# A change to a kernel

A Trainium2 kernel in Tile for eight cores. Each change is traced through the code before it is run; then its result is given, and at the end why.

## The inputs

From the reference program:

~~~python
D_MODEL = 1024
BATCH = 1
SEQ = 512
DEPTH = 1
DA_HEADS = 4
DA_QK_DIM = 64
DA_V_DIM = 2 * DA_QK_DIM
SB_HEADS = 8
SB_DIM = 64
DIL_PAIRS = ((128, 1), (512, 4), (2048, 16))
DIL_GROUPS = len(DIL_PAIRS)
DIL_HEADS_PER_GROUP = 4
DIL_HEADS = DIL_GROUPS * DIL_HEADS_PER_GROUP
DIL_DIM = 128
N_BRANCHES = 3
Q_BLOCK = 128
D_FF = 4 * D_MODEL
PLE_DIM = 256
REL_BUCKETS = 32
REL_MAX_DIST = 2048
BIAS_HEADS = DA_HEADS + DIL_HEADS
DEEPNORM_ALPHA = (2 * DEPTH) ** 0.25
DEEPNORM_BETA = (8 * DEPTH) ** -0.25
LN_EPS = 1e-5
RMS_EPS = 1e-5
IN_SIZES = (
    DA_HEADS * 2 * DA_QK_DIM, DA_HEADS * 2 * DA_QK_DIM, DA_HEADS * DA_V_DIM,
    SB_HEADS * SB_DIM, SB_HEADS * SB_DIM, SB_HEADS * SB_DIM,
    DIL_HEADS * DIL_DIM, DIL_HEADS * DIL_DIM, DIL_HEADS * DIL_DIM,
    N_BRANCHES * D_MODEL,
)
VALUE_SLOTS = (2, 5, 8)
IN_COLS = sum(IN_SIZES)
DA_OUT = DA_HEADS * DA_V_DIM
SB_OUT = SB_HEADS * SB_DIM
DIL_OUT = DIL_HEADS_PER_GROUP * DIL_DIM
def setup_float32(seed: int = 0) -> dict:
    key = jax.random.key(0)
    ks = jax.random.split(key, 20)
    f32 = jnp.float32
    nrm = lambda k, shape, s: jax.random.normal(k, shape, f32) * s
    col_scale = jnp.concatenate([jnp.full((s,), DEEPNORM_BETA if idx in VALUE_SLOTS else 1.0, f32)
                                 for idx, s in enumerate(IN_SIZES)])
    return {
        "x": nrm(ks[0], (BATCH, SEQ, D_MODEL), 1.0),
        "p": nrm(ks[1], (DEPTH, BATCH, SEQ, PLE_DIM), 1.0),
        "w_in": nrm(ks[2], (DEPTH, D_MODEL, IN_COLS), D_MODEL ** -0.5) * col_scale,
        "da_lambda": nrm(ks[3], (DEPTH, 4, DA_QK_DIM), 0.1),
        "da_norm": 1.0 + nrm(ks[4], (DEPTH, DA_V_DIM), 0.02),
        "w_branch_da": nrm(ks[5], (DEPTH, DA_OUT, D_MODEL), DA_OUT ** -0.5),
        "w_branch_sb": nrm(ks[6], (DEPTH, SB_OUT, D_MODEL), SB_OUT ** -0.5),
        "w_branch_dil": nrm(ks[7], (DEPTH, DIL_OUT, D_MODEL), DIL_OUT ** -0.5),
        "w_out": nrm(ks[8], (DEPTH, D_MODEL, D_MODEL), D_MODEL ** -0.5 * DEEPNORM_BETA),
        "ln1_g": 1.0 + nrm(ks[9], (DEPTH, D_MODEL), 0.02),
        "ln1_b": nrm(ks[10], (DEPTH, D_MODEL), 0.02),
        "w_up": nrm(ks[11], (DEPTH, D_MODEL, D_FF), D_MODEL ** -0.5),
        "w_down": nrm(ks[12], (DEPTH, D_FF, D_MODEL), D_FF ** -0.5 * DEEPNORM_BETA),
        "w_ple_gate": nrm(ks[13], (DEPTH, D_MODEL, D_MODEL), D_MODEL ** -0.5),
        "w_ple": nrm(ks[14], (DEPTH, PLE_DIM, D_MODEL), PLE_DIM ** -0.5 * DEEPNORM_BETA),
        "ln2_g": 1.0 + nrm(ks[15], (DEPTH, D_MODEL), 0.02),
        "ln2_b": nrm(ks[16], (DEPTH, D_MODEL), 0.02),
        "rel_bias": nrm(ks[17], (REL_BUCKETS, BIAS_HEADS), 0.3),
    }
def setup_float32(seed=0):
    import zlib
    import numpy as np
    out = dict(_drawn_inputs(seed))
    spreads = {}
    factors = {'da_lambda': 8.0,
     'da_norm': 22.946,
     'ln1_g': 2.783,
     'ln1_b': 2.817,
     'ln2_g': 8.232,
     'ln2_b': 8.189,
     'w_branch_dil': 3.966}
    for name, (base, spread) in spreads.items():
        noise = np.random.default_rng([zlib.crc32(name.encode()), seed]).standard_normal(out[name].shape)
        drawn = base * np.exp(spread * noise) if base else spread * noise
        out[name] = __import__('jax').numpy.asarray(drawn.astype(out[name].dtype))
    for name, factor in factors.items():
        out[name] = (out[name] * factor).astype(out[name].dtype)
    return out
def setup_inputs():
    return {k: jnp.asarray(v).astype(jnp.bfloat16) for k, v in setup_float32(0).items()}
~~~

## The kernel

This version passes the check below. Parts that the changes do not touch are left out, as marked.

~~~python
import math
import ml_dtypes
import numpy as np
import concourse.bass as bass
from concourse import mybir
from concourse.replica_groups import get_cc_xor_peer_info
BF = mybir.dt.bfloat16
F32 = mybir.dt.float32
ACT = mybir.ActivationFunctionType
ALU = mybir.AluOpType
AX = mybir.AxisListType
ALPHA = 2.0 ** 0.25
NEG = -30000.0
LN_EPS = 1e-5
RMS_EPS = 1e-5
LAM_INIT = 0.8 - 0.6 * math.exp(0.0)
def input_shard_spec():
    c8 = ("core_a", "core_b", "hbm")
    return {
        "p": (None, None, c8, None),
        "w_up": (None, None, c8),
        "w_down": (None, c8, None),
    }
def _bucket(d):
    d = np.maximum(d, 0)
    lr = np.log(np.maximum(d, 1).astype(np.float32) / np.float32(16)) / np.float32(math.log(2048 / 16))
    large = 16 + (lr.astype(np.float32) * np.float32(16)).astype(np.int32)
    return np.where(d < 16, d, np.minimum(large, 31))
def _onehot(dist, valid):
    n = len(dist)
    oh = np.zeros((33, n), np.float32)
    b = np.where(valid, _bucket(dist), 32)
    oh[b, np.arange(n)] = 1.0
    return oh
def _consts():
# ... lines 36 to 39 left out
    mask = np.where(i[:, None] >= i[None, :], NEG, 0.0)
    c = np.concatenate([eye, flip, neg_l, mask], axis=1).astype(ml_dtypes.bfloat16)
    pair = np.where((i[:, None] % 32) == (i[None, :] % 32), 1.0 / 1024, 0.0).astype(np.float32)
    z = np.arange(770)
    d = 511 - z
    oh_da = _onehot(d, d >= 0)
    oh_g0 = _onehot(d, (d >= 0) & (d <= 128))
    oh_nat = np.stack([oh_da, oh_g0], axis=1).astype(ml_dtypes.bfloat16)
    z = np.arange(384)
    s = 255 - z
    oh_g1 = _onehot(2 * s, (s >= 0) & (s % 2 == 0))
    oh_g2 = _onehot(2 * s, (s >= 0) & (s % 8 == 0))
    oh_own = np.concatenate([oh_g1, oh_g2], axis=1).astype(ml_dtypes.bfloat16)
    return c, pair, oh_nat, oh_own
def kernel(tc, ins, outs):
# ... lines 55 to 64 left out
    with (
# ... lines 66 to 68 left out
        tc.psum_pool(name="ps1", bufs=2) as ps1,
        tc.psum_pool(name="ps2", bufs=1) as ps2,
        tc.tile_pool(name="dr", bufs=1, space=bass.MemoryType.DRAM) as dr,
    ):
        def bank(name, shape=(128, 512), dt=F32):
            return ps.tile(list(shape), dt, name=name, tag="pj")
        def small(name, shape=(128, 512), dt=F32):
            return ps1.tile(list(shape), dt, name=name, tag="sm")
        def wide(name):
            return ps2.tile([128, 512], F32, name=name + "a", tag="za"), ps2.tile([128, 1024], F32, name=name + "b", tag="zb")
        x_sb = sb.tile([128, 4, 1024], BF, name="x_sb", tag="B")
        cst = sb.tile([128, 8 * 128], BF, name="cst")
        eye, flip, neg_l, maskn, neg_1, meanm, eye_ah, eye_al = (cst[:, k * 128:(k + 1) * 128] for k in range(8))
        oho = sb.tile([33, 768], BF, name="oho")
        ohn = sb.tile([33, 2, 768], BF, name="ohn", tag="I")
        rbf = sb.tile([33, 16], BF, name="rbf")
        rb4 = sb.tile([33, 4, 4], BF, name="rb4")
        w_sb = sb.tile([128, 8, 3, 64], BF, name="w_sb", tag="H")
# ... lines 87 to 100 left out
        w_da = sb.tile([128, 2, 8, 128], BF, name="w_da", tag="D")
        w_dl = sb.tile([128, 4, 8, 128], BF, name="w_dl", tag="A")
# ... lines 103 to 116 left out
        w_gt = sb.tile([128, 8, 384], BF, name="w_gt", tag="E")
        sp.dma_start(out=w_gt[:], in_=wv[:, :, bass.ds(pid * 384 + 7680, 384)])
        sp.dma_start(out=w_da[:, 0], in_=wv[:, :, bass.ds(head * 128, 128)])
        w_x = [sb.tile([128, 2, 8, 128], BF, name=f"w_x{j}") for j in range(2)]
        wcv = w_in[0].rearrange("(k p) (c n) -> p c k n", p=128, n=512)
        def load_dl(s, g):
            sp.dma_start(out=w_dl[:, s * g], in_=wv[:, :, bass.ds(head * 128 + (3072 + s * 1536 + g * 512), 128)])
        epsc = sb.tile([128, 2], F32, name="epsc")
        pool_e.memset(epsc[:, 0:1], RMS_EPS)
        pool_e.memset(epsc[:, 1:2], LN_EPS)
        sel = sb.tile([2, 2], F32, name="sel")
        sel_d = nc.inline_tensor(np.array([[-1.0, 0.0], [0.0, 1.0]], np.float32), name="c_sel")
        sp.dma_start(out=sel[:], in_=sel_d[:, :])
        onef = sb.tile([1, 1], F32, name="onef")
        pool_e.memset(onef[:], 1.0)
        sb_src = sb.tile([128, 8, 64], BF, name="sb_src")
        sb_rec = sb.tile([128, 8, 64], BF, name="sb_rec")
        da_src = sb.tile([128, 8, 32], BF, name="da_src")
        da_rec = sb.tile([128, 8, 32], BF, name="da_rec")
        dl_src = sb.tile([128, 8, 32], BF, name="dl_src")
        dl_rec = sb.tile([128, 8, 32], BF, name="dl_rec")
        kvx = sb.tile([128, 2, 2, 512], BF, name="kvx")
        g_src = sb.tile([128, 8, 3, 64], BF, name="g_src")
        g_rec = sb.tile([128, 8, 3, 64], BF, name="g_rec")
        x1_src = sb.tile([128, 8, 64], BF, name="x1_src")
        y_all = sb.tile([128, 2, 8, 4, 64], BF, name="y_all")
        st_src = sb.tile([2, 64], BF, name="st_src")
        st_all = sb.tile([128, 8, 64], BF, name="st_all")
        pool_e.memset(st_all[:], 0.0)
        ln1z = sb.tile([128, 8, 128], BF, name="ln1z")
        pool_e.memset(ln1z[:], 0.0)
        c_rec = sb.tile([128, 2, 8, 256], BF, name="c_rec")
        o_src = sb.tile([128, 2, 256], BF, name="o_src")
        o_all = sb.tile([128, 2, 8, 256], BF, name="o_all")
        with tc.collective(
            replica_groups=groups,
            shared_outs=[kvx[:], w_x[0][:], w_x[1][:], sb_rec[:], da_rec[:], dl_rec[:], g_rec[:], y_all[:], st_all[0:2], c_rec[:], o_all[:]],
            sems=16,
        ) as cc:
            def a2a(k, dst, src, pat):
                inc = cc.remote_dma_broadcast_einops(dst, src, remote_sem=cc.sems[k], rearrange=pat)
                cc.wait_inc(cc.sems[k], inc, acquire=[dst])
            def ag(k, dst, src, pat):
                inc = cc.remote_dma_broadcast_einops(dst, src, remote_sem=cc.sems[k], repeat=pat)
                cc.wait_inc(cc.sems[k], inc, acquire=[dst])
            def proj(dst, w, rhs):
                for k in range(8):
                    pe.matmul(dst, lhsT=w[:, k], rhs=rhs[:, k, :], start=(k == 0), stop=(k == 7))
            def projv(dst, xs, lo, w):
                for k in range(8):
                    pe.matmul(dst, lhsT=xs[:, k, lo:lo + 128], rhs=w[:, k, :], start=(k == 0), stop=(k == 7))
            with tc.manual_schedule():
                wz = sb.tile([128, 512], BF, name="wz", tag="F2")
# ... lines 170 to 173 left out
                xT = sb.tile([128, 8, 512], BF, name="xT", tag="C")
                xw = sb.tile([128, 8, 256], BF, name="xw", tag="G")
                for t in range(4):
# ... lines 177 to 179 left out
                    dve.tensor_copy(xT[:, 0:4, t * 128:(t + 1) * 128], tp[:, 0:4, :])
                    act.copy(xT[:, 4:8, t * 128:(t + 1) * 128], tp[:, 4:8, :])
                    pool_e.tensor_copy(xw[:, :, t * 64:(t + 1) * 64], xT[:, :, bass.ds(ppar + t * 128, 64, step=2)])
                for n, w_ in enumerate((w_da[:, 1], w_dl[:, 3])):
                    b_ = bank(f"kv{n}")
                    proj(b_[:], w_, xT)
                    (dve.tensor_copy, act.copy)[n](kvx[:, 0, n], b_[:])
                for arm in tc.SwitchCoreId([mybir.EngineType.Pool]):
                    peer = get_cc_xor_peer_info(arm.logical, 1, node_id_4=arm.node_id_4)
                    cc.remote_dma(kvx[:, 1], kvx[:, 0], remote_sem=cc.sems[14], pid=peer.peer_pid, routing_id=peer.peer_routing_id, dma_engine_mask=peer.peer_dma_mask)
                    cc.wait_inc(cc.sems[14], bin(peer.peer_dma_mask).count("1"), acquire=[kvx[:, 1]])
                ln_s = sb.tile([4, 768], BF, name="ln_s", tag="F")
# ... lines 192 to 199 left out
                ln_d = dr.tile([4, 768], BF, name="ln_d")
# ... lines 201 to 205 left out
                tda = sb.tile([128, 512], BF, name="tda", tag="TD")
                tdl = sb.tile([128, 896], BF, name="tdl")
                sq = sb.tile([64, 512], BF, name="sq")
                sk = sb.tile([64, 512], BF, name="sk")
                sv = sb.tile([128, 4, 64], BF, name="sv")
# ... lines 211 to 226 left out
                w_o = sb.tile([128, 8, 1024], BF, name="w_o")
                wov = ins["w_out"][0].rearrange("(k p) n -> p k n", p=128)
                w_u = sb.tile([128, 8, 512], BF, name="w_u", tag="B")
                def load_br(b, nm):
                    t_ = w_br[b] = sb.tile([128, 4, 1024], BF, name=nm)
                    for k in range(4):
                        sp.dma_start(out=t_[:, k], in_=ins[nm][0].rearrange("(k p) n -> p k n", p=128)[:, k])
                load_br(0, "w_branch_sb")
                lam_t = sb.tile([128, 4, 64], BF, name="lam_t")
                sp.dma_start(out=lam_t[:].rearrange("p a b -> p (a b)"), in_=ins["da_lambda"][0:1].rearrange("o a b -> o (a b)").to_broadcast([128, 256]))
                ng_t = sb.tile([128, 1], BF, name="ng_t")
                with nc.allow_non_contiguous_dma(reason="tiny"):
                    sp.dma_start(out=ng_t[:], in_=ins["da_norm"][0:1, :].rearrange("o f -> f o"))
                p_t = sb.tile([64, 256], BF, name="p_t")
                sp.dma_start(out=p_t[:], in_=ins["p"][0, 0])
                ln1r = sb.tile([16, 128], BF, name="ln1r", tag="Z")
# ... lines 243 to 250 left out
                def gate(j):
                    gp = bank(f"gp{j}")
                    proj(gp[:], w_gt[:, :, j * 128:(j + 1) * 128], xT)
                    return gp
                def gate_act(j, gp):
                    ge = wk.tile([128, 512], F32, name="ge", tag="f32w")
                    act.activation(ge[:], gp[:], ACT.Exp, scale=-1.0)
                    act.activation(ge[:], ge[:], ACT.Ln, bias=1.0)
                    act.activation(g_src[:, :, j, :], ge[:].rearrange("p (s f) -> p s f", s=8), ACT.Exp, scale=-1.0)
                gate_act(0, gate(0))
                za, zb = wide("z")
                zoff = {0: 0, 1: 512, 3: 896, 2: 1024}
                def zslice(o_, n):
                    return za[:, o_:o_ + n] if o_ < 512 else zb[:, o_ - 512:o_ - 512 + n]
                for i in (0, 1, 3, 2):
                    o_, w_ = zoff[i], 512 - 128 * i
                    pe.matmul(zslice(o_, w_), lhsT=sk[:, i * 128:(i + 1) * 128], rhs=sq[:, i * 128:], start=(i != 3), stop=False, skip_group_check=True)
                    pe.matmul(zslice(o_, 128), lhsT=eye, rhs=maskn, start=False, stop=False, skip_group_check=True)
                zm = sb.tile([128, 1280], F32, name="zm", tag="J")
                spb = sb.tile([128, 1280], BF, name="spb")
                parts = (slice(0, 512), slice(512, 1280))
                zp = (za[:, :], zb[:, 0:768])
                for sl, z_ in zip(parts, zp):
                    dve.tensor_scalar_min(zm[:, sl], z_, 30.0)
# ... lines 275 to 280 left out
                for i in range(4):
                    for j in range(i, 4):
                        w_ = 512 - 128 * j
                        o_ = zoff[i] + (j - i) * 128
                        pe.matmul(zslice(o_, w_), lhsT=(neg_l if j == i else neg_1), rhs=spb[:, zoff[j]:zoff[j] + w_], start=False, stop=True, skip_group_check=True)
                aT = sb.tile([128, 1280], BF, name="aT")
                for sl, z_ in zip(parts, zp):
                    act.activation(aT[:, sl], z_, ACT.Exp)
                gate_act(2, gp2)
                dq = sb.tile([128, 256], BF, name="dq")
                dk = sb.tile([128, 2, 512], BF, name="dk")
                dv = sb.tile([128, 4, 128], BF, name="dv")
                lk0 = sb.tile([128, 512], BF, name="lk0")
                lv0 = sb.tile([128, 4, 128], BF, name="lv0")
                vt = sb.tile([128, 2, 512], BF, name="vt", tag="F2")
                xo = sb.tile([128, 8, 64], BF, name="xo")
# ... lines 297 to 317 left out
                for n, dst in enumerate((dv, lv0)):
                    vtp = bank(f"vtp{n}", (128, 4, 128), BF)
                    for t in range(4):
                        pe.transpose(vtp[:, t, :], vt[:, n, t * 128:(t + 1) * 128], eye)
                    (dve.tensor_copy, act.copy)[n](dst[:], vtp[:])
                so = small("so", (128, 4, 64))
                for t in range(4):
# ... lines 325 to 327 left out
                so2 = sb.tile([128, 4, 2, 64], BF, name="so2")
                dve.tensor_copy(so2[:, :, 0, :], so[:])
                act.copy(so2[:, :, 1, :], so[:])
                da_a, da_b = wide("das")
                dview = {(0, 0): (0, 256), (0, 1): (256, 256), (1, 0): (512, 512), (1, 1): (1024, 512)}
                dsl = {}
                for (qt, m), (o_, w_) in dview.items():
                    d_ = dsl[qt, m] = da_a[:, o_:o_ + w_] if qt == 0 else da_b[:, o_ - 512:o_ - 512 + w_]
                    pe.matmul(d_, lhsT=dq[:, qt * 128:(qt + 1) * 128], rhs=dk[:, m, :w_], start=True, stop=True)
                dmx = sb.tile([128, 4], F32, name="dmx")
                dsum = sb.tile([128, 4], F32, name="dsum")
                dpr = sb.tile([128, 1536], BF, name="dpr", tag="J2")
# ... lines 340 to 343 left out
                lq = sb.tile([128, 3, 256], BF, name="lq")
                lk = sb.tile([128, 2, 256], BF, name="lk")
                lv = sb.tile([128, 2, 2, 128], BF, name="lv")
                LS = 128 ** -0.5
                tdl0 = sb.tile([128, 512], BF, name="tdl0", tag="TD")
# ... lines 349 to 360 left out
                lm = sb.tile([128, 2, 64], F32, name="lm")
# ... lines 362 to 367 left out
                ln1 = sb.tile([128, 2, 8], BF, name="ln1")
# ... lines 369 to 371 left out
                ln1f = sb.tile([128, 8], F32, name="ln1f")
# ... lines 373 to 375 left out
                g1x = sb.tile([128, 2, 8, 64], BF, name="g1x", tag="I")
# ... lines 377 to 381 left out
                pT = sb.tile([128, 2, 64], BF, name="pT")
                dve.tensor_copy(pT[:], pT_p[:])
                ls_a, ls_b = wide("dls")
                lsx = (ls_a[:, 0:512], ls_b[:, 0:896])
                segs = [
# ... lines 387 to 397 left out
                lmx = sb.tile([128, 2], F32, name="lmx")
                lsum = sb.tile([128, 2], F32, name="lsum")
                lpr = sb.tile([128, 1408], BF, name="lpr", tag="J")
                dpt = sb.tile([128, 12, 128], BF, name="dpt", tag="PT")
                def dapt(n0, nb):
                    tps = small(f"dpt{n0}", (128, nb, 128), BF)
                    for n in range(nb):
                        pe.transpose(tps[:, n, :], dpr[:, (n0 + n) * 128:(n0 + n + 1) * 128], eye)
                    return tps
                lspan = ((0, 512), (512, 1408))
                def dil_max(qt):
                    dve.tensor_tensor_reduce(lsx[qt], lsx[qt], (tdl0[:], tdl[:])[qt], -1.0, 3.0e38, ALU.add, ALU.min, lmx[:, qt:qt + 1])
                def dil_exp(qt):
                    a, b = lspan[qt]
                    act.activation(lpr[:, a:b], lsx[qt], ACT.Exp, scale=-1.0, bias=lmx[:, qt:qt + 1], accum_out=lsum[:, qt:qt + 1])
                lms = sb.tile([128, 2], F32, name="lms")
                rl = sb.tile([128, 2], F32, name="rl")
                t0_, t1_ = dapt(0, 4), dapt(4, 8)
                dil_max(0)
                dil_exp(0)
                dil_max(1)
                act.copy(dpt[:, 0:4], t0_[:])
                dve.tensor_copy(dpt[:, 4:8], t1_[:, 0:4])
                dve.tensor_copy(dpt[:, 8:12], t1_[:, 4:8])
                dve.reduce_sum(lms[:], lm[:], axis=AX.X)
                dil_exp(1)
                act.activation(lms[:], lms[:], ACT.Exp)
                b_ = bank("lv12", (128, 2, 2, 128))
                for g in range(2):
                    for t in range(2):
                        projv(b_[:, g, t, :], xw, t * 128, w_x[g][:, 1])
                nlam = sb.tile([128, 1], F32, name="nlam")
                dve.tensor_tensor(nlam[:], lms[:, 1:2], lms[:, 0:1], ALU.subtract)
                dve.tensor_scalar_add(nlam[:], nlam[:], -LAM_INIT)
                ng = sb.tile([128, 1], F32, name="ng")
                dve.tensor_scalar_mul(ng[:], ng_t[:], 1.0 - LAM_INIT)
                r_ = sb.tile([128, 4], F32, name="r_")
                dve.reciprocal(r_[:], dsum[:])
                dve.tensor_scalar(r_[:, 1:4:2], r_[:, 1:4:2], nlam[:], None, ALU.mult)
                act.copy(lv[:], b_[:])
                dop = small("dop", (128, 2, 2, 128))
                for qt in range(2):
                    for m in range(2):
                        nb = 2 * (qt + 1)
                        n0 = (4 if qt else 0) + m * nb
                        for n in range(nb):
                            pe.matmul(dop[:, qt, m, :], lhsT=dpt[:, n0 + n, :], rhs=dv[:, n, :], start=(n == 0), stop=(n == nb - 1))
                t1 = sb.tile([128, 2, 128], F32, name="t1")
                of = sb.tile([128, 2, 128], F32, name="of")
                ss = sb.tile([128, 2], F32, name="ss")
                ob = sb.tile([128, 2, 128], BF, name="ob")
                def da_mix(qt):
                    dve.tensor_scalar(t1[:, qt], dop[:, qt, 1], r_[:, 2 * qt + 1:2 * qt + 2], None, ALU.mult)
                    dve.scalar_tensor_tensor(of[:, qt], dop[:, qt, 0], r_[:, 2 * qt:2 * qt + 1], t1[:, qt], ALU.mult, ALU.add)
                def da_sq(qt):
                    act.activation(t1[:, qt], of[:, qt], ACT.Square, accum_out=ss[:, qt:qt + 1])
                lpt = sb.tile([128, 11, 128], BF, name="lpt", tag="J2")
                def dilpt(n0, nb, pool):
                    tps = pool(f"lpt{n0}", (128, nb, 128), BF)
                    for n in range(nb):
                        pe.transpose(tps[:, n, :], lpr[:, (n0 + n) * 128:(n0 + n + 1) * 128], eye)
                    return tps
                tp0, tp4, tp8 = dilpt(0, 4, small), dilpt(4, 4, bank), dilpt(8, 3, bank)
                act.copy(lpt[:, 0:4], tp0[:])
                da_mix(0)
                dve.tensor_copy(lpt[:, 4:8], tp4[:])
                act.copy(lpt[:, 8:11], tp8[:])
                dve.reciprocal(rl[:], lsum[:])
                da_sq(0)
                uv_p, _ = wide("uv")
                def uvmm(ks):
                    for k in ks:
                        pe.matmul(uv_p[:], lhsT=ln1z[:, k], rhs=w_u[:, k, :], start=(k == 0), stop=(k == 7))
                da_mix(1)
                da_sq(1)
                uvmm(range(0, 2))
                act.activation(ss[:], ss[:], ACT.Ln, bias=epsc[:, 0:1], scale=1.0 / 128)
                act.activation(ss[:], ss[:], ACT.Exp, scale=-0.5)
                sbm = sb.tile([128, 4, 64], BF, name="sbm")
                rv = sb_rec[:].rearrange("p (k two) f -> p k two f", two=2)
                pool_e.tensor_copy(sbm[0:64], rv[0:64, :, 0, :])
                pool_e.tensor_copy(sbm[64:128], rv[64:128, :, 1, :])
                dar = da_rec[:].rearrange("p (h two) v -> p h v two", two=2)
                dlr = dl_rec[:].rearrange("p (h two) v -> p h v two", two=2)
                gv = g_rec[:].rearrange("p r j f -> p (r j) f")
                def bmm(b, eps, rhs_, js):
                    for j in js:
                        for k in range(4):
                            pe.matmul(eps[j // 4][:, j % 4, :], lhsT=w_br[b][:, k, j * 128:(j + 1) * 128], rhs=rhs_[:, k], start=(k == 0), stop=(k == 3))
                def branch(b, rhs_, js=range(8)):
                    if b == 0:
                        e_ = bank("ep0", (128, 8, 64))
                        eps = (e_[:, 0:4], e_[:, 4:8])
                    else:
                        eps = (bank(f"ep{b}a", (128, 4, 64))[:], small(f"ep{b}b", (128, 4, 64))[:])
                    mg = sb.tile([128, 8, 64], BF, name=f"mg{b}")
                    bmm(b, eps, rhs_, js)
                    return eps, mg, (1, 0, 2)[b] * 8
                def merge(eps, mg, gb, prev=None):
                    for hf in range(2):
                        hs = slice(hf * 4, hf * 4 + 4)
                        dve.tensor_tensor(mg[:, hs], eps[hf], gv[:, gb + hf * 4:gb + hf * 4 + 4], ALU.mult)
                        if prev is not None:
                            dve.tensor_tensor(mg[:, hs], mg[:, hs], prev[:, hs], ALU.add)
                    return mg
                def wout(mg, jh, kh):
                    for k in range(kh * 4, kh * 4 + 4):
                        for j in range(jh * 4, jh * 4 + 4):
                            pe.matmul(mps[jh][:, j % 4, :], lhsT=w_o[:, k, j * 128:(j + 1) * 128], rhs=mg[:, k, :], start=False, stop=k == 7, skip_group_check=True)
                vs = [lv0[:, 0], lv0[:, 1], lv[:, 0, 0], lv[:, 1, 0],
                      lv0[:, 1], lv0[:, 2], lv0[:, 3], lv[:, 0, 0], lv[:, 0, 1], lv[:, 1, 0], lv[:, 1, 1]]
                lo_ = small("lo", (128, 2, 128))
                for qt, (n0, nb) in enumerate(((0, 4), (4, 7))):
                    for n in range(nb):
                        pe.matmul(lo_[:, qt, :], lhsT=lpt[:, n0 + n, :], rhs=vs[n0 + n], start=(n == 0), stop=(n == nb - 1))
                obl = sb.tile([128, 2, 128], BF, name="obl")
                br0 = branch(0, sbm[:], range(4))
                for qt in range(2):
                    dve.tensor_scalar(obl[:, qt], lo_[:, qt], rl[:, qt:qt + 1], None, ALU.mult)
                pool_e.tensor_copy(w_o[0:1, 4:5, 0:1], obl[0:1, 1:2, 0:1].rearrange("p o f -> p f o"))
                for k in range(4, 5):
                    sp.dma_start(out=w_o[:, k], in_=wov[:, k])
                for qt in range(2):
                    act.mul(ob[:, qt], of[:, qt], ss[:, qt:qt + 1])
                ot = small("lot", (128, 256))
                for qt in range(2):
                    pe.matmul(ot[:, qt * 128:(qt + 1) * 128], lhsT=obl[:, qt], rhs=flip, start=True, stop=True)
                dve.tensor_copy(dl_src[:].rearrange("p a b -> p (a b)"), ot[:])
                a2a(2, dl_rec[:], dl_src[:], "R p S f -> S p R f")
                bmm(0, br0[0], sbm[:], range(4, 8))
                pool_e.tensor_copy(w_o[0:1, 5:8, 0:1], dl_src[0:1, 5:8, 0:1])
                for k in range(5, 8):
                    sp.dma_start(out=w_o[:, k], in_=wov[:, k])
                w_pl = sb.tile([128, 2, 1024], BF, name="w_pl")
                pool_e.tensor_copy(w_pl[0:1, 0:2, 0:1], dl_src[0:1, 0:2, 0:1])
                for k in range(2):
                    sp.dma_start(out=w_pl[:, k], in_=ins["w_ple"][0].rearrange("(k p) n -> p k n", p=128)[:, k])
                ot = small("dot", (128, 256))
                for qt in range(2):
                    pe.matmul(ot[:, qt * 128:(qt + 1) * 128], lhsT=ob[:, qt], rhs=flip, start=True, stop=True)
                act.mul(da_src[:].rearrange("p a b -> p (a b)"), ot[:], ng[:])
                uvmm(range(2, 5))
                a2a(1, da_rec[:], da_src[:], "R p S f -> S p R f")
                mg0 = merge(*br0)
                ln2 = sb.tile([128, 2, 256], BF, name="ln2")
                for qc in range(4):
                    for q, nm in enumerate(("ln2_g", "ln2_b")):
                        sp.dma_start(out=ln2[qc * 32:(qc + 1) * 32, q, :], in_=ins[nm][0:1, qc * 256:(qc + 1) * 256].to_broadcast([32, 256]))
                pair = sb.tile([128, 128], F32, name="pair")
                sp.dma_start(out=pair[:], in_=pair_d[:, :])
                w_us = sb.tile([128, 8, 512], BF, name="w_us", tag="C")
                for k in range(4):
                    act.mul(w_us[:, k], w_u[:, k], ln1f[:, k:k + 1])
                for k in range(4, 8):
                    dve.tensor_scalar(w_us[:, k], w_u[:, k], ln1f[:, k:k + 1], None, ALU.mult)
                def pquarter(dst, lhs, rhs, n, t, ks=None):
                    for k in ks or range(n):
                        for qc in range(4):
                            pe.matmul(dst[qc * 32:(qc + 1) * 32, t * 256:(t + 1) * 256], lhsT=lhs[:, k, t * 32:(t + 1) * 32], rhs=rhs[k][:, qc * 256:(qc + 1) * 256],
                                      start=(k == 0 and t == 0), stop=(k == n - 1), skip_group_check=True)
                br2 = branch(2, dlr)
                mg2 = merge(*br2, mg0)
                mg1 = merge(*branch(1, dar), mg2)
                mps = [bank(f"mp{h}", (128, 4, 64))[:] for h in range(2)]
                for k in range(8):
                    for e in (eye_ah, eye_al):
                        pe.matmul(mps[k // 4][:, k % 4, :], lhsT=e, rhs=xo[:, k, :], start=(k % 4 == 0 and e is eye_ah), stop=False, skip_group_check=True)
                uvmm(range(5, 8))
                uv = sb.tile([128, 512], BF, name="uv")
                act.copy(uv[:], uv_p[:])
                wout(mg1, 0, 0)
                wout(mg1, 0, 1)
                wout(mg1, 1, 0)
                wout(mg1, 1, 1)
                pw = sb.tile([128, 512], BF, name="pw", tag="H")
                y3 = sb.tile([128, 3, 8, 64], BF, name="y3", tag="F2")
                y1, dd, dsq = (y3[:, q] for q in range(3))
                dve.tensor_copy(y1[:, 0:4], mps[0])
                act.copy(y1[:, 4:8], mps[1])
                for hf in range(2):
                    hs = slice(hf * 4, hf * 4 + 4)
                    ag(4 + hf, y_all[:, hf].rearrange("p r k f -> p r (k f)"), y1[:, hs].rearrange("p k f -> p (k f)"), "R p f -> S p R f")
                oza, ozb = wide("oz")
                mu_p = oza[:, 0:64]
                va_p = ozb[:, 0:64]
                for k in range(8):
                    pe.matmul(mu_p, lhsT=meanm, rhs=y1[:, k, :], start=(k == 0), stop=(k == 7))
                for hf in range(2):
                    hs = slice(hf * 4, hf * 4 + 4)
                    dve.tensor_tensor(dd[:, hs], y1[:, hs], mu_p.unsqueeze(1).to_broadcast([128, 4, 64]), ALU.subtract)
                    if hf == 0:
                        act.activation(dsq[:, hs], dd[:, hs], ACT.Square)
                    else:
                        dve.tensor_tensor(dsq[:, hs], dd[:, hs], dd[:, hs], ALU.mult)
                pw_p = small("pw_p")
                pquarter(pw_p, pT, [w_pl[:, 0], w_pl[:, 1]], 2, 0)
                pquarter(pw_p, pT, [w_pl[:, 0], w_pl[:, 1]], 2, 1)
                for k in range(8):
                    pe.matmul(va_p, lhsT=meanm, rhs=dsq[:, k, :], start=(k == 0), stop=(k == 7))
                lnv = sb.tile([128, 64], F32, name="lnv", tag="Z")
                act.activation(lnv[:], va_p, ACT.Ln, bias=epsc[:, 1:2])
                sg2 = sb.tile([2, 64], F32, name="sg2")
                act.activation(sg2[:], lnv[0:2], ACT.Exp, scale=0.5)
                rsb = sb.tile([128, 64], BF, name="rsb")
                act.activation(rsb[:], lnv[:], ACT.Exp, scale=-0.5)
                rs2 = sb.tile([1, 64], F32, name="rs2")
                act.activation(rs2[:], lnv[0:1], ACT.Exp)
                dve.tensor_scalar(sg2[:], sg2[:], sel[:, 1:2], None, ALU.mult)
                dve.scalar_tensor_tensor(st_src[:], mu_p[0:2], sel[:, 0:1], sg2[:], ALU.mult, ALU.add)
                ag(6, st_all[0:2], st_src[:], "R p f -> S p R f")
                act.copy(pw[:], pw_p[:])
                for hf in range(2):
                    hs = slice(hf * 4, hf * 4 + 4)
                    dve.tensor_tensor(dd[:, hs], dd[:, hs], g1x[:, 0, hs], ALU.mult)
                    dve.tensor_tensor(dd[:, hs], dd[:, hs], rsb[:].unsqueeze(1).to_broadcast([128, 4, 64]), ALU.mult)
                    dve.tensor_tensor(x1_src[:, hs], dd[:, hs], g1x[:, 1, hs], ALU.add)
                w_pga = sb.tile([128, 4, 1024], BF, name="w_pga", tag="A")
                w_pgs = [w_pga[:]] + [w_[:].rearrange("p a k n -> p a (k n)") for w_ in w_x]
                w_pg = [w_[:, k] for w_ in w_pgs for k in range(w_.shape[1])]
                for w_ in w_pgs:
                    pool_e.tensor_copy(w_[0:1, :, 0:1], st_all[0:1, 0:w_.shape[1], 0:1])
                wpgv = ins["w_ple_gate"][0].rearrange("(k p) n -> p k n", p=128)
                w_d = sb.tile([128, 4, 1024], BF, name="w_d")
                pool_e.tensor_copy(w_d[0:1, :, 0:1], st_all[0:1, 0:4, 0:1])
                for k in range(4):
                    sp.dma_start(out=w_d[:, k], in_=ins["w_down"][0].rearrange("(k p) n -> p k n", p=128)[:, k])
                for k in range(8):
                    sp.dma_start(out=w_pg[k], in_=wpgv[:, k])
                hid = sb.tile([128, 4, 512], BF, name="hid", tag="D")
                hps = {}
                def up_half(j, hf):
                    if hf == 0:
                        hps[j] = bank(f"hp{j}", (128, 4, 8, 16))
                    for k in range(hf * 4, hf * 4 + 4):
                        pe.matmul(hps[j][:], lhsT=w_us[:, k, j * 128:(j + 1) * 128],
                                  rhs=y_all[:, k // 4, :, k % 4, :].rearrange("p r (b i) -> p b r i", b=4), start=(k == 0), stop=False)
                def up_end(j):
                    hp = hps[j]
                    pe.matmul(hp[:], lhsT=uv[:, j * 128:(j + 1) * 128], rhs=st_all[:].rearrange("p r (b i) -> p b r i", b=4), start=False, stop=True)
                    hpf = hp[:].rearrange("p b r i -> p (b r i)")
                    for hf in range(1 if j < 3 else 2):
                        cs = slice(0, 512) if j < 3 else slice(hf * 256, hf * 256 + 256)
                        hr = wk.tile([128, 512], BF, name="hr", tag="bfw")
                        act.activation(hr[:, cs], hpf[:, cs], ACT.Relu)
                        dve.tensor_tensor(hid[:, j, cs], hr[:, cs], hr[:, cs], ALU.mult)
                for j in range(2):
                    up_half(j, 0)
                for j in range(2):
                    up_half(j, 1)
                    up_end(j)
                for j in range(2, 4):
                    up_half(j, 0)
                    up_half(j, 1)
                    up_end(j)
                c_all = sb.tile([128, 8, 2, 256], BF, name="c_all", tag="B")
                y2 = sb.tile([128, 2, 256], F32, name="y2", tag="G")
                mv = sb.tile([128, 2, 2], F32, name="mv")
                sgf = sb.tile([128, 2, 256], F32, name="sgf", tag="E")
                sgb = sb.tile([128, 2, 256], BF, name="sgb")
                base = sb.tile([128, 2, 256], F32, name="base", tag="PT")
                rq_p = ozb[:, 512:514]
                for t in range(2):
                    for qc in range(4):
                        pe.matmul(rq_p[qc * 32:(qc + 1) * 32, t:t + 1], lhsT=rs2[:, t * 32:(t + 1) * 32], rhs=onef[:], start=True, stop=True, skip_group_check=True)
                rq = sb.tile([128, 2], F32, name="rq")
                dve.tensor_copy(rq[:], rq_p)
                epq = sb.tile([128, 2], F32, name="epq")
                dve.scalar_tensor_tensor(epq[:], rq[:], LN_EPS, rq[:], ALU.mult, ALU.mult)
                arq = sb.tile([128, 2], F32, name="arq")
                dve.tensor_scalar(arq[:], rq[:], ALPHA, None, ALU.mult)
                cpa, cpb = wide("cp")
                cps = (cpa[:, 0:256], cpb[:, 0:256])
                pp = small("pp")
                bp = small("bp")
                abp = wk.tile([128, 512], F32, name="abp", tag="f32w")
                def resid():
                    for t in range(2):
                        for k in range(8):
                            qc, kk = k // 2, k % 2
                            pe.matmul(bp[qc * 32:(qc + 1) * 32, t * 256 + kk * 128:t * 256 + (kk + 1) * 128], lhsT=x1_src[:, k, t * 32:(t + 1) * 32], rhs=eye, start=True, stop=True, skip_group_check=True)
                    for t in range(2):
                        act.mul(abp[:, t * 256:(t + 1) * 256], bp[:, t * 256:(t + 1) * 256], arq[:, t:t + 1])
                def ple_mm(t, ks=None):
                    pquarter(pp, x1_src, w_pg, 8, t, ks)
                def ple(t):
                    ts_ = slice(t * 256, (t + 1) * 256)
                    sg = sgf[:, t]
                    act.activation(sg, pp[:, ts_], ACT.Exp, scale=-1.0)
                    act.activation(sg, sg, ACT.Ln, bias=1.0)
                    act.activation(sgb[:, t], sg, ACT.Exp, scale=-1.0)
                    ple_base(t)
                def ple_base(t):
                    ts_ = slice(t * 256, (t + 1) * 256)
                    dve.tensor_tensor(sgb[:, t], sgb[:, t], pw[:, ts_], ALU.mult)
                    dve.scalar_tensor_tensor(base[:, t], sgb[:, t], rq[:, t:t + 1], abp[:, ts_], ALU.mult, ALU.add)
                got = [0, 0]
                def down(t, qc, mid=None):
                    fp = bank(f"fp{t}{qc}", (128, 2, 256))
                    for b, k in (((0, 0), (1, 0), (0, 1), (1, 1), (0, 2), (1, 2), (0, 3), (1, 3)) if t == qc == 0 else [(b, k) for b in range(2) for k in range(4)]):
                            if mid is not None and (b, k) == (1, 0):
                                mid()
                            bb = t * 2 + b
                            first = b == 0 and k == 0 if t == qc == 0 else k == 0
                            pe.matmul(fp[:, b, :], lhsT=hid[:, k, bb * 128:(bb + 1) * 128], rhs=w_d[:, k, qc * 256:(qc + 1) * 256], start=first, stop=(k == 3), skip_group_check=True)
                    n = t * 4 + qc
                    src = c_all[:, n]
                    if n == 7:
                        act.copy(src, fp[:])
                    elif n % 2 == 0:
                        act.copy(src, fp[:])
                    else:
                        dve.tensor_copy(src, fp[:])
                    inc = cc.remote_dma_broadcast_einops(c_rec[qc * 32:(qc + 1) * 32, t], src, remote_sem=cc.sems[7 + t], rearrange="R (S i) b f -> S (b i) R f")
                    got[t] += inc
                    if qc == 3:
                        cc.wait_inc(cc.sems[7 + t], got[t], acquire=[c_rec[:, t]])
                vv = sb.tile([128, 2], F32, name="vv")
                mean = sb.tile([128, 2], F32, name="mean")
                def reduce_half(t):
                    cq = cps[t]
                    for r in range(8):
                        pe.matmul(cq, lhsT=eye, rhs=c_rec[:, t, r, :], start=(r == 0), stop=(r == 7))
                    dve.scalar_tensor_tensor(y2[:, t], cq, 1.0, base[:, t], ALU.mult, ALU.add, accum_out=mv[:, t, 0:1])
                    act.activation(sgf[:, t], y2[:, t], ACT.Square, accum_out=mv[:, t, 1:2])
                def norm_mm(t):
                    pe.matmul(cpb[:, 512 + 4 * t:514 + 4 * t], lhsT=pair[:], rhs=mv[:, t], start=True, stop=True)
                def norm_var(t):
                    st = cpb[:, 512 + 4 * t:514 + 4 * t]
                    dve.tensor_copy(mean[:, t:t + 1], st[:, 0:1])
                    dve.scalar_tensor_tensor(vv[:, t:t + 1], mean[:, t:t + 1], mean[:, t:t + 1], st[:, 1:2], ALU.mult, ALU.subtract, reverse1=True)
                def norm_sub(t):
                    dve.scalar_tensor_tensor(y2[:, t], y2[:, t], mean[:, t:t + 1], ln2[:, 0], ALU.subtract, ALU.mult)
                def norm_ln(t):
                    act.activation(vv[:, t:t + 1], vv[:, t:t + 1], ACT.Ln, bias=epq[:, t:t + 1])
                def norm_exp(t):
                    act.activation(vv[:, t:t + 1], vv[:, t:t + 1], ACT.Exp, scale=-0.5)
                def norm_out(t):
                    dve.scalar_tensor_tensor(o_src[:, t], y2[:, t], vv[:, t:t + 1], ln2[:, 1], ALU.mult, ALU.add)
                def send_half(t):
                    if t == 0:
                        ag(9, o_all[:, 0], o_src[:, 0], "R p f -> S p R f")
                    else:
                        for h in range(4):
                            ag(10 + h, o_all[h * 32:(h + 1) * 32, 1], o_src[h * 32:(h + 1) * 32, 1], "R p f -> S p R f")
                def store_half(t):
                    ov = out[0].rearrange("(r t2 tok) (q c) -> t2 q tok r c", r=8, t2=2, q=4)
                    for qc in range(4):
                        (sp if qc % 2 == 0 or t == 0 else act).dma_start(out=ov[t, qc], in_=o_all[qc * 32:(qc + 1) * 32, t])
                for qc in range(4):
                    down(0, qc)
                resid()
                ple_mm(0)
                ple(0)
                down(1, 0)
                def mid():
                    ple_mm(1, range(0, 3))
                    norm_mm(0)
                    norm_var(0)
                    norm_ln(0)
                    norm_exp(0)
                    norm_sub(0)
                    norm_out(0)
                down(1, 1, lambda: reduce_half(0))
                down(1, 2, mid)
                down(1, 3)
                send_half(0)
                store_half(0)
                ple_mm(1, range(3, 8))
                sg = sgf[:, 1]
                act.activation(sg, pp[:, 256:512], ACT.Exp, scale=-1.0)
                act.activation(sg, sg, ACT.Ln, bias=1.0)
                act.activation(sgb[:, 1], sg, ACT.Exp, scale=-1.0)
                ple_base(1)
                reduce_half(1)
                norm_mm(1)
                norm_var(1)
                norm_ln(1)
                norm_exp(1)
                norm_sub(1)
                norm_out(1)
                send_half(1)
                store_half(1)
~~~

## The check

Each version is built for the chip and then run in the instruction-level simulator with its race detector on. The run must end, and the outputs must be finite and agree with the reference within bounds. A version can fail by a data race, a semaphore race, a deadlock, NaN or inf, wrong values, a read of memory that it has not written, or a refusal by the build. The simulator fills memory that was never written with NaN and refuses most reads of bytes that still belong to an earlier tile. Tile gives a tile its slot at its first write; tiles of one tag take their slots in the order in which the code first writes them, while other ready work may be reordered; a deadlock over slots is found when the kernel is built.

## Change 1, to the kernel above

~~~diff
--- before.py
+++ after.py
@@ -562,9 +562,6 @@
                 for k in range(8):
                     for e in (eye_ah, eye_al):
                         pe.matmul(mps[k // 4][:, k % 4, :], lhsT=e, rhs=xo[:, k, :], start=(k % 4 == 0 and e is eye_ah), stop=False, skip_group_check=True)
-                uvmm(range(5, 8))
-                uv = sb.tile([128, 512], BF, name="uv")
-                act.copy(uv[:], uv_p[:])
                 wout(mg1, 0, 0)
                 wout(mg1, 0, 1)
                 wout(mg1, 1, 0)
@@ -589,6 +586,7 @@
                         act.activation(dsq[:, hs], dd[:, hs], ACT.Square)
                     else:
                         dve.tensor_tensor(dsq[:, hs], dd[:, hs], dd[:, hs], ALU.mult)
+                uvmm(range(5, 8))
                 pw_p = small("pw_p")
                 pquarter(pw_p, pT, [w_pl[:, 0], w_pl[:, 1]], 2, 0)
                 pquarter(pw_p, pT, [w_pl[:, 0], w_pl[:, 1]], 2, 1)
@@ -605,6 +603,8 @@
                 dve.tensor_scalar(sg2[:], sg2[:], sel[:, 1:2], None, ALU.mult)
                 dve.scalar_tensor_tensor(st_src[:], mu_p[0:2], sel[:, 0:1], sg2[:], ALU.mult, ALU.add)
                 ag(6, st_all[0:2], st_src[:], "R p f -> S p R f")
+                uv = sb.tile([128, 512], BF, name="uv")
+                act.copy(uv[:], uv_p[:])
                 act.copy(pw[:], pw_p[:])
                 for hf in range(2):
                     hs = slice(hf * 4, hf * 4 + 4)
@@ -701,9 +701,7 @@
                             pe.matmul(fp[:, b, :], lhsT=hid[:, k, bb * 128:(bb + 1) * 128], rhs=w_d[:, k, qc * 256:(qc + 1) * 256], start=first, stop=(k == 3), skip_group_check=True)
                     n = t * 4 + qc
                     src = c_all[:, n]
-                    if n == 7:
-                        act.copy(src, fp[:])
-                    elif n % 2 == 0:
+                    if n > 3 or n % 2 == 0:
                         act.copy(src, fp[:])
                     else:
                         dve.tensor_copy(src, fp[:])
@@ -713,9 +711,13 @@
                         cc.wait_inc(cc.sems[7 + t], got[t], acquire=[c_rec[:, t]])
                 vv = sb.tile([128, 2], F32, name="vv")
                 mean = sb.tile([128, 2], F32, name="mean")
+                csum = sb.tile([128, 256], F32, name="csum", tag="TD")
+                def reduce_dve(h):
+                    fs = slice(h * 128, (h + 1) * 128)
+                    dve.reduce_sum(csum[:, fs], c_rec[:, 0, :, fs].rearrange("p r f -> p f r"), axis=AX.X)
                 def reduce_half(t):
-                    cq = cps[t]
-                    for r in range(8):
+                    cq = cps[t] if t else csum[:]
+                    for r in range(8) if t else ():
                         pe.matmul(cq, lhsT=eye, rhs=c_rec[:, t, r, :], start=(r == 0), stop=(r == 7))
                     dve.scalar_tensor_tensor(y2[:, t], cq, 1.0, base[:, t], ALU.mult, ALU.add, accum_out=mv[:, t, 0:1])
                     act.activation(sgf[:, t], y2[:, t], ACT.Square, accum_out=mv[:, t, 1:2])
@@ -747,6 +749,7 @@
                     down(0, qc)
                 resid()
                 ple_mm(0)
+                reduce_dve(0)
                 ple(0)
                 down(1, 0)
                 def mid():
@@ -757,7 +760,9 @@
                     norm_exp(0)
                     norm_sub(0)
                     norm_out(0)
-                down(1, 1, lambda: reduce_half(0))
+                down(1, 1)
+                reduce_dve(1)
+                reduce_half(0)
                 down(1, 2, mid)
                 down(1, 3)
                 send_half(0)
~~~

### Trace

1. Hunks in order.
 - Hunk 1 deletes `uvmm(range(5, 8))`, the `uv` tile and `act.copy(uv[:], uv_p[:])` ahead of `wout`.
 - Hunk 2 puts `uvmm(range(5, 8))` after the `dd`/`dsq` loop, before `pw_p`. It touches PSUM tile `uv_p` (tag `za`), `ln1z` and `w_u`.
 - Hunk 3 puts `uv` and its copy after `ag(6, ...)`, before the `pw` copy on ACT.
 - Hunk 4 sends the copies of `c_all` for n = 4..7 to ACT.
 - Hunk 5 adds `csum` (tag `TD`, fp32 [128, 256]) and `reduce_dve(h)`, and makes `reduce_half(0)` read `csum` instead of PSUM `cps[0]`.
 - Hunk 6 calls `reduce_dve(0)` between `ple_mm(0)` and `ple(0)`.
 - Hunk 7 replaces the `lambda: reduce_half(0)` inside `down(1, 1)` with `reduce_dve(1)` and `reduce_half(0)` after it.

2. Hunk 2, contraction values. `uvmm` runs k = 0,1, then k = 2,3,4, then k = 5,6,7, with `start=(k == 0)` and `stop=(k == 7)`. All eight terms are still issued, once each. `ln1z` and `w_u` are not rewritten between the old and new places: the next tile of tag `B` is `c_all`, first written in `down(0, 0)`, and `w_us` is a separate tile. The sum itself is unchanged if its bank survives.

3. Does the bank survive? `uv_p, _ = wide("uv")` returns a tile `[128, 512]` fp32 with `tag="za"` from `ps2`, declared `bufs=1`. That is 512 x 4 = 2048 bytes, a whole bank, and the tag has one slot. The next `wide` call is `oza, ozb = wide("oz")`, whose `oza` has the same tag. Its first write is in `mu_p = oza[:, 0:64]`, by `pe.matmul(mu_p, lhsT=meanm, rhs=y1[:, k, :], start=(k == 0), ...)` at k = 0.

4. Lifetimes in the old order: `uvmm(0..1)`, `uvmm(2..4)`, `uvmm(5..7)`, `act.copy(uv[:], uv_p[:])`, the `wout` calls, then the first write of `oza`. Every accessor of `uv_p` stood before the claim on its slot, so the claim waited only on earlier work.

5. Lifetimes in the new order on PE: `uvmm(0..1)`, `uvmm(2..4)`, `wout` four times, `mu_p` matmuls k = 0..7, `uvmm(5..7)`, `pquarter` twice, `va_p` matmuls. On ACT the copy from `uv_p` comes after the `lnv`, `sg2`, `rsb` and `rs2` activations.
 - `uv_p` took the only `za` slot at its first write, `uvmm(0..1)`, and is released only after its last accessor, the ACT copy.
 - `mu_p` at k = 0 needs that slot, so it waits for the copy.
 - The copy needs `uvmm(5..7)`, which stand behind `mu_p` on PE.

6. A second path closes the same circle. The copy follows `act.activation(lnv[:], va_p, ACT.Ln, ...)` on ACT. `va_p` needs `dsq`, made from `dd`, made by `dve.tensor_tensor(dd[:, hs], y1[:, hs], mu_p...)`. So in ACT's written order the copy also waits on `mu_p`, which waits on the copy.

7. Could the scheduler lift `uvmm(5..7)` and the copy ahead of `mu_p`? Their operands are ready, so free reordering would break the circle. The code, however, stands inside `with tc.manual_schedule():`, and the claim and the release it needs both hang on instructions written in the opposite order on two engines. The order of the body is evidently meant to be kept. This is the one doubt left; the Trainium skill does not say how the builder treats it.

8. Could `oza` share the bank instead of waiting? `ps2` has one buffer per tag and `uva` and `oza` are distinct tiles, so the second gets an address only from the first's release. A silent overwrite, where the Trainium skill's PSUM page says a start flag clears the written-bits of the whole bank in the quadrants written, is therefore not reached.

9. Hunk 3 on its own: `uv` is written before `up_end(0)` reads it as `lhsT=uv[:, ...]`. `up_end` comes after both `ag(6, ...)` and the copy in the text. No use of `uv` lies between the old and the new place.

10. Hunk 4: n = 4, 5, 6, 7 all satisfy `n > 3`, so ACT copies; n = 0, 2 ACT, n = 1, 3 DVE, as before. ACT may read PSUM and write bf16 to SBUF. Each copy precedes its own `remote_dma_broadcast_einops`.

11. Hunk 5, `csum`: 256 x 4 = 1024 bytes, and the `TD` tiles `tda` and `tdl0` are 512 x 2 = 1024 bytes, so the slot does not grow. The last printed reader of `tdl0` is `dil_max(0)`, long before. Claim order `tda`, `tdl0`, `csum` matches the text.

12. `reduce_dve(0)` covers columns 0..127 and `reduce_dve(1)` 128..255. The input `c_rec[:, 0, :, fs]` rearranged to `p f r` is [128, 128, 8], reduced over r, giving [128, 128] in fp32. Both the operand and the output lie in SBUF, legal for VectorE. Are the bytes there? `down(0, 3)` issues `cc.wait_inc(cc.sems[7], got[0], acquire=[c_rec[:, 0]])` before the call. Halves for t = 1 land in `c_rec[:, 1]`, which does not overlap.

13. `reduce_half(0)`: `cq = csum[:]`, and the loop `for r in range(8) if t else ()` is empty, so no matmul targets SBUF. Both halves of `csum` are written by then, and `base[:, 0]` by `ple(0)`. For t = 1 the eight matmuls into `cpb[:, 0:256]` remain. `cpa` is now never written, so it claims no slot.

14. Hunk 7: `down(1, 2, mid)` calls `norm_mm(0)` after `reduce_half(0)`, so `mv[:, 0]` has both accumulators. `norm_mm(0)` writes columns 512..513 of `cpb`, in its second bank, apart from columns 0..255. `ozb`, the earlier `zb` tile, was last read by `dve.tensor_copy(rq[:], rq_p)`, earlier in the text.

15. Weighing. Hunks 4 to 7 close on the acquire, on sizes and on order. Hunks 1 to 3 leave a circle over the single `za` slot: `mu_p` needs the release of `uv_p`, which needs the ACT copy, which needs `uvmm(5..7)` behind `mu_p` on PE. In written order it is met on every run, before any value is computed. The forecast is a slot deadlock found at the build, unless the builder reorders ready PE work within the manual schedule.

Verdict before the run: it deadlocks (chance of passing: 8 in 100).

### Result

The version deadlocked.

~~~text
concourse.bass_interp.DeadlockException: Deadlock detected!
Tile oza_3549 (needed by I-3551, InstMatmult from kernel.py::581) is waiting for a slot of tag 'za' of pool 'ps2' (bufs=1); all of that tag's slots are held by uva_3271.
If the tiles on a line above must be live at the same time, raise bufs= for their tag or give some of them another tag.
Core 0, ins I-3552, InstMatmult from kernel.py::581 deadlocked waiting for instruction I-3551, InstMatmult from kernel.py::581 to start in instruction I-3552
Core 0, ins I-3553, InstMatmult from kernel.py::581 deadlocked waiting for instruction I-3552, InstMatmult from kernel.py::581 to start in instruction I-3553
Core 0, ins I-3559, InstTensorTensor from kernel.py::584 deadlocked waiting for instruction I-3558, InstMatmult from kernel.py::581 to complete in instruction I-3559
Core 0, ins I-3560, InstActivation from kernel.py::586 deadlocked waiting for instruction I-3559, InstTensorTensor from kernel.py::584 to complete in instruction I-3560
Core 0, ins I-3561, InstTensorTensor from kernel.py::584 deadlocked waiting for instruction I-3558, InstMatmu
~~~

## Trying a fix

Step 5 found this circle: I-3551 at line 581 is `mu_p`'s first matmul, `oza_3549` its tile, `uva_3271` the holder `uv_p`. Line 584 subtracts `mu_p` and 586 squares; the message is cut there. Exchanging the statistics' tags and copying `uv` before `lnv` cuts both of its paths.

~~~diff
--- before.py
+++ after.py
@@ -576,6 +576,6 @@
                     ag(4 + hf, y_all[:, hf].rearrange("p r k f -> p r (k f)"), y1[:, hs].rearrange("p k f -> p (k f)"), "R p f -> S p R f")
                 oza, ozb = wide("oz")
-                mu_p = oza[:, 0:64]
-                va_p = ozb[:, 0:64]
+                mu_p = ozb[:, 0:64]
+                va_p = oza[:, 0:64]
                 for k in range(8):
                     pe.matmul(mu_p, lhsT=meanm, rhs=y1[:, k, :], start=(k == 0), stop=(k == 7))
@@ -588,4 +588,6 @@
                         dve.tensor_tensor(dsq[:, hs], dd[:, hs], dd[:, hs], ALU.mult)
                 uvmm(range(5, 8))
+                uv = sb.tile([128, 512], BF, name="uv")
+                act.copy(uv[:], uv_p[:])
                 pw_p = small("pw_p")
                 pquarter(pw_p, pT, [w_pl[:, 0], w_pl[:, 1]], 2, 0)
@@ -604,6 +606,4 @@
                 dve.scalar_tensor_tensor(st_src[:], mu_p[0:2], sel[:, 0:1], sg2[:], ALU.mult, ALU.add)
                 ag(6, st_all[0:2], st_src[:], "R p f -> S p R f")
-                uv = sb.tile([128, 512], BF, name="uv")
-                act.copy(uv[:], uv_p[:])
                 act.copy(pw[:], pw_p[:])
                 for hf in range(2):
~~~

`mu_p` now claims `zb`, whose last printed user, `dil_exp(1)`, stands earlier. `va_p` waits for `za`, but `uvmm(5..7)` precede it on PE and the `uv` copy precedes `lnv` on ACT. `rq_p` sits in the second bank of `ozb`, apart from `mu_p`, and PSUM does not grow. The remaining risk is a fault in `csum` or `reduce_dve` that the deadlock hid; sizes and order there look sound. Chance of passing: 87 in 100.

The patched version passed the check.

The run confirms that the build orders the patched version and that the check passes with hunks 4 to 7 in place; the patched version was not run on a chip. No run tested one of those hunks alone. The patch cures the fault. It gives up the late place of the `uv` copy, after `ag(6, ...)`: the copy now stands before `lnv`, and `va_p` waits for it. `uvmm(range(5, 8))` stays late.

## Why change 1 failed

The rule that decides the case comes from the message and the slot rules given with the check: a tile takes its slot at its first write, and with `bufs=1` a second tile of the tag waits for the last accessor of the first. Before the change, `uvmm(range(5, 8))` and the copy out of `uv_p` both stood ahead of the first `mu_p` matmul, so that claim waited only on earlier work.

On a chip. The build stops while the instructions are being ordered, so no program exists and nothing reaches a chip.

The trace in hindsight. Step 5 decided it, and it holds. The doubt in step 7, whether the scheduler could lift `uvmm(5..7)` and the copy ahead of `mu_p`, is settled: the build did not. Its "evidently meant to be kept" was a guess that held. Step 6's second path through `va_p` follows from the code; the printed message shows its `dd` and Square links and stops before `va_p`. The passes in steps 10 to 14 fit the patched version, which keeps those edits; step 9's place for the copy is not kept there. Step 14's order for `zb` also still holds, since `rq` is read before `cpb` is first written.

To carry over. When the last accessor of a tile, such as the last accumulating matmul or the evacuation of a PSUM tile, is moved later under `manual_schedule`, look for first writes of tiles of the same tag between the old and the new place. The write that needs the held slot, with `bufs=1` the next one, waits for the moved accessor. That is a deadlock when the accessor, or anything that it needs, stands behind that write on its engine or waits for its result.
